# Transformer layer with two attention branches, gated feed-forward and RMS norms

A Trainium2 kernel in raw Bass, and a series of changes to it. Each change is traced through the code, then its result is given.

The kernel runs one transformer layer over 512 rows with explicit semaphores: SP and ScalarE issue the DMAs, TensorE multiplies, ScalarE and VectorE split each operand into high and low parts, and GpSimd does small row work. All weights but gate and up pass through the four-slot ring `raw`, in which unit `u` is loaded, split by ScalarE (`w_hi_done`), split by VectorE (`w_lo_done`) and used by TensorE. The gate and up products use seven block products per double tile, whose weights are held in the three-slot ring `t_raw`; `post_first` and `post_second` combine each of 44 tiles into `gu_out`, and `store_gu` sends it to `gu_mid` in DRAM. The down phase loads tiles back with `load_gu`, eight to a chunk, and adds the products to `x_res`. The mixed rows `x_mix[n]` are spilled to `x_mid` beforehand, so that their on-chip bytes can be reused.

## The inputs

The reference program's inputs, by name, type and shape:

~~~text
x: float32 [1, 512, 2048]
attn_norm: float32 [1, 2048]
w_in: float32 [1, 2048, 4352]
sinks: float32 [1, 16]
out_norm_a: float32 [1, 1024]
out_norm_b: float32 [1, 1024]
w_out: float32 [1, 2048, 2048]
ffn_norm: float32 [1, 2048]
w_gate: float32 [1, 2048, 5632]
w_up: float32 [1, 2048, 5632]
w_down: float32 [1, 5632, 2048]
final_norm: float32 [2048]
~~~

## The kernel

This version passes the check below. Parts that the changes do not touch are left out, as marked.

~~~python
import numpy as np
import concourse.bass as bass
from concourse import mybir
from concourse.alu_op_type import AluOpType as ALU
ACT = mybir.ActivationFunctionType
AX_X = mybir.AxisListType.X
F32 = mybir.dt.float32
F32R = mybir.dt.float32r
BYTES = 4
P = 128
SEQ = 512
D = 2048
DH = 64
HEADS = 16
D_A = HEADS * DH
D_KV = 2 * DH
IN_COLS = 3 * D_A + D_A + 2 * D_KV
FF = 5632
EPS = 1e-6
NT = SEQ // P
KD = D // P
NC = D // SEQ
PAIRS = HEADS // 2
RING = 4
AHEAD = RING - 1
UNIT = 512
WINDOW = 128
BIG = 1.0e30
FLOOR = 3.0e38
U_KVB = 0
U_PAIR = 8
U_OUT = U_PAIR + 16 * PAIRS
U_DOWN = U_OUT + 64
TILES = FF // P
CHUNK = 8
CHUNKS = (TILES - 4) // CHUNK
U_LAST = U_DOWN + 4 * CHUNK * CHUNKS
G_MIX = 8
G_DOWN = G_MIX + NC
TAKEN_MIX = 4 * G_DOWN
TAKEN_DOWN = TAKEN_MIX + 16 * CHUNKS
DOUBLES = KD // 4
QUAD = 7
HALF = SEQ // 2
RING_T = 3
ALL_T = DOUBLES * TILES
LOOP_G = 6
BANK_Q, BANK_K, BANK_V = 0, 1, 4
BANK_S = (2, 3)
BANK_PT, BANK_O = 5, 7
BANK_G = (0, 4, 6, 1)
BANK_X = (2, 3, 5, 7)
BANK_SET = (BANK_G, BANK_X)
START_SPLITS = ([(0, 0), (0, 1)], [(0, 2)], [(0, 3), (1, 0)], [(1, 1)])
FIRST_SQ = 4 * (NC - 1)
LAST = [(t, n) for n in range(NC) for t in (0, 1)] + [(t, n) for t in (2, 3) for n in range(NC)]
LAST_BANK = (0, 4, 6, 1, 2, 3, 5, 7)
PRODUCTS = [(1, 6, 0, 0), (4, 0, 0, 1), (0, 4, 1, 0), (6, 3, 1, 1), (2, 5, 2, 0), (3, 1, 2, 1), (5, 2, 3, 0)]
BOTH, CROSS, OTHER, SPREAD = 0, 1, 2, 3
S_A = [(3, 2, 0, 0, 512, 768), (2, 3, 0, 0, 384, 384), (0, 3, 384, 0, 128, 0), (1, 2, 0, 0, 256, 128)]
S_B = [(0, 2, 0, 0, 128, 0), (1, 2, 128, 0, 256, 128), (2, 3, 0, 128, 256, 384), (3, 3, 256, 256, 256, 640)]
E_A = {b: (e, k0) for b, _, _, k0, _, e in S_A}
E_B = {b: (e, k0) for b, _, _, k0, _, e in S_B}
PT_A = [[(0, (0, 1, 2, 3), 0)], [(1, (1, 2, 3), 0), (3, (3,), 384)], [(2, (2, 3), 0)]]
PT_B = [[(0, (0, 1), 0), (1, (1, 2), 256)], [(2, (2, 3), 0), (3, (3,), 256)]]
ROUNDS = 10
HEAD = [("A", 0, 0), ("A", 1, 3), ("B", 0, 6), ("B", 1, 8)]
def build(nc, x, attn_norm, w_in, sinks, out_norm_a, out_norm_b, w_out, ffn_norm,
# ... lines 69 to 81 left out
    ones = sb("ones", [P, P])
    gains = sb("gains", [P, 2 * KD + 2 * PAIRS])
    sink = sb("sink", [P, HEADS])
    neg_sink = sb("neg_sink", [P, HEADS])
# ... lines 86 to 91 left out
    inv = sb("inv", [P, 8])
    neg_gain = sb("neg_gain", [P, KD])
    r2_sign = sb("r2_sign", [P, NT])
    place_w = spot[0]
# ... lines 96 to 99 left out
    place_x = spot[0]
    h_hi = sb("h_hi", [P, KD, SEQ], F32R)
    place_y = spot[0]
    h_lo = sb("h_lo", [P, KD, SEQ], F32R)
    place_o = spot[0]
    o_t = sb("o_t", [P, 2 * PAIRS, SEQ])
# ... lines 106 to 132 left out
    T_SIZE, RAW_SIZE, S_SIZE = 14336, 9216, 7168
# ... lines 134 to 144 left out
    places_s = [place_s + T_SIZE * j for j in range(4)] + [place_s4, place_s4 + T_SIZE, place_g, place_act2]
    s_hi = [sb(f"s_hi{j}", [P, QUAD, HALF], F32R, at=places_s[j]) for j in range(KD // 2)]
    s_lo = [sb(f"s_lo{j}", [P, QUAD, HALF], F32R, at=places_s[j] + S_SIZE) for j in range(KD // 2)]
    s_raw = sb("s_raw", [P, 9, HALF], at=place_ez)
    places_r = [place_raw0, place_raw1, place_w]
# ... lines 150 to 168 left out
    bank = [nc.alloc_psum_tensor(f"bank{i}", [P, 512], F32) for i in range(8)]
    def sem(name):
        return nc.alloc_semaphore(name)
# ... lines 172 to 175 left out
    consts_loaded, ident_loaded, ones_done, gains_loaded = sem("consts_loaded"), sem("ident_loaded"), sem("ones_done"), sem("gains_loaded")
    xt_ready, xt_hi_done, xt_lo_done = sem("xt_ready"), sem("xt_hi_done"), sem("xt_lo_done")
    sq_done, sq_last_done, total_done, mean_done, inv_done = sem("sq_done"), sem("sq_last_done"), sem("total_done"), sem("mean_done"), sem("inv_done")
    wide_done, rbc_ready, rbc_done = sem("wide_done"), sem("rbc_ready"), sem("rbc_done")
    acc_taken, gains_turned, gains_done = sem("acc_taken"), sem("gains_turned"), sem("gains_done")
# ... lines 181 to 194 left out
    gs_done, silu_done, act_done = sem("gs_done"), sem("silu_done"), sem("act_done")
    x_spilled, x_back = sem("x_spilled"), sem("x_back")
    s_raw_done, s_sum_done, s_hi_done, s_lo_done = sem("s_raw_done"), sem("s_sum_done"), sem("s_hi_done"), sem("s_lo_done")
    t_loaded = [sem(f"t_loaded{r}") for r in range(RING_T)]
    t_sum_done, t_hi_done, t_lo_done, t_used = sem("t_sum_done"), sem("t_hi_done"), sem("t_lo_done"), sem("t_used")
    crossed_done, post_done = sem("crossed_done"), sem("post_done")
    gu_stored = [sem(f"gu_stored{r}") for r in range(2)]
    gu_loaded = [sem(f"gu_loaded{k}") for k in range(CHUNK)]
    neg_gain_done, sign_done = sem("neg_gain_done"), sem("sign_done")
# ... lines 204 to 210 left out
    G_ATTN, G_FFN, G_OUT = 0, KD, 2 * KD
    block = nc.Block()
    block.__enter__()
    def col_in(kind, p):
        return {"q": 0, "k": D_A, "v": 2 * D_A, "qb": 3 * D_A}[kind] + p * P
    def ahead(v4, s):
        return (v4, AHEAD) if s == 0 else (v4 + 1, s - 1)
    def x_bank(k):
        return bank[BANK_X[k % 4]]
    def mix_bank(n, q):
        return bank[BANK_SET[n % 2][q]]
    def last_weights(n, k):
        if n == 0:
            return w_hi[:, k, :], w_lo[:, k, :]
        return last_hi[:, 4 * n + k - 4, :], last_lo[:, 4 * n + k - 4, :]
    def mix_act(k):
        return (act_hi[:, k, :], act_lo[:, k, :]) if k < 4 else (act2_hi[:, k - 4, :], act2_lo[:, k - 4, :])
    def with_bank(blocks, i):
        return max(j for j, b in enumerate(blocks) if b[1] == blocks[i][1]) + 1
    def wait_group(eng, group, t, last_unit):
        if t < NT - 1:
            eng.wait_ge(grp_ready, 3 * group + t + 1)
        else:
            eng.wait_ge(w_used, last_unit + 1)
    def half_banks(gj, which):
        return bank[BANK_SET[gj % 2][which]][:, :].rearrange("p (a c) -> p a c", c=HALF)
    def double_loads(r, g, d):
        for dst, w in ((t_raw[r][:, 0:2, :, :], w_gate2), (t_raw[r][:, 7:9, :, :], w_up2)):
            yield (dst.rearrange("p j q c -> p (j q) c"),
                   w[512 * d:512 * (d + 1), bass.ds(g * P, P)].rearrange("(k p) c -> p k c", p=P))
    @block.sync
    def _(sp):
        def load(u4, s, src, first=False):
            if not first:
                sp.wait_ge(w_lo_done, 4 * u4 - 3 + s)
            dst = raw[:, s, :]
            if len(src.shape) == 3:
                dst = dst.rearrange("p (k c) -> p k c", c=P)
            sp.dma_start(dst, src).then_inc(raw_loaded[s], 16)
        def tall(w, j, col):
            return w[512 * j:512 * (j + 1), bass.ds(col, P)].rearrange("(k p) c -> p k c", p=P)
        sp.dma_start(ident[:, :], c_ident).then_inc(ident_loaded, 16)
        for n in range(2 * NC):
            cols = slice(256 * n, 256 * (n + 1))
            sp.dma_start(x_first[:, :, cols], x2[:, cols].rearrange("(t p) c -> p t c", p=P)).then_inc(x_loaded[n], 16)
            if n % 2:
                load(0, n // 2, tall(w_in2, n // 2, 4 * D_A), first=True)
        for j in range(4):
            load(1, j, tall(w_in2, j, 4 * D_A + D_KV))
        with sp.Fori(0, PAIRS) as p:
            for c, kind in enumerate(("q", "k", "v", "qb")):
                for j in range(4):
                    load(U_PAIR // 4 + 4 * p + c, j, tall(w_in2, j, col_in(kind, p)))
        with sp.Fori(0, 2) as g:
            for n in range(NC):
                for k in range(4):
                    load(U_OUT // 4 + 4 * g + n, k, w_out2[bass.ds(g * 512 + P * k, P), 512 * n:512 * (n + 1)])
        for n in range(NC):
            for k in range(8):
                load((U_OUT + 32 + 8 * n + k) // 4, k % 4, w_out2[D_A + P * k:D_A + P * (k + 1), 512 * n:512 * (n + 1)])
        def load_double(i, j):
            r = j % RING_T
            g, d = LOOP_G * i + j // DOUBLES, j % DOUBLES
            loads = list(double_loads(r, g, d))
            sp.wait_ge(t_lo_done, 24 * i + j - 2)
            for dst, src in loads:
                sp.dma_start(dst, src).then_inc(t_loaded[r], 16)
        def store_gu(i, gj):
            dst = gu_mid[bass.ds(LOOP_G * i + gj, 1), :, :].rearrange("o p c -> p (o c)")
            sp.wait_ge(post_done, 4 * (LOOP_G * i + gj) + 4)
            sp.dma_start(dst, gu_out[gj % 2][:, :, :].rearrange("p a c -> p (a c)")).then_inc(gu_stored[gj % 2], 16)
        sp.wait_ge(w_lo_done, U_DOWN)
        for dst, src in double_loads(2, 0, 2):
            sp.dma_start(dst, src).then_inc(t_loaded[2], 16)
        for j in range(3, 8):
            load_double(0, j)
        with sp.Fori(0, 7) as i:
            for j in range(8, 32):
                load_double(i, j)
                if j % 4 == 2:
                    store_gu(i, j // 4 - 2)
        def load_gu(i, k):
            src = gu_mid[bass.ds(8 * i + k, 1), :, :].rearrange("o p c -> p (o c)")
            if isinstance(i, int) and i < 2:
                sp.wait_ge(gu_stored[k % 2], 16 * (4 * i + k // 2 + 1))
            if not (isinstance(i, int) and i == 0):
                sp.wait_ge(act_lo_done, 16 + 8 * (i - 1) + k + 1)
            sp.dma_start(gu_s[k][:, :, :].rearrange("p a c -> p (a c)"), src).then_inc(gu_loaded[k], 16)
        def load_down(i, s):
            n, k = s // 8, s % 8
            load(U_DOWN // 4 + 8 * i + s // 4, s % 4, w_down2[bass.ds(i * 1024 + P * k, P), 512 * n:512 * (n + 1)])
        load_gu(0, 0)
        sp.wait_ge(t_lo_done, ALL_T - 2)
        for s in range(4):
            load_down(0, s)
        for k in (1, 2):
            sp.wait_ge(t_lo_done, ALL_T - 1)
            load_gu(0, k)
        for k in (3, 4):
            sp.wait_ge(t_lo_done, ALL_T)
            load_gu(0, k)
        store_gu(7, 0)
        sp.wait_ge(t_used, ALL_T)
        for k in (5, 6, 7):
            load_gu(0, k)
        sp.wait_ge(x_spilled, 16 * NC)
        for t in range(NT):
            sp.dma_start(x_res[:, t, :], x_mid[P * t:P * (t + 1), :]).then_inc(x_back, 16)
        for s in range(4, 32):
            load_down(0, s)
            if s == 15:
                store_gu(7, 1)
            if 16 <= s < 24:
                load_gu(1, s - 16)
        for r in range(2):
            sp.wait_ge(gu_stored[r], 16 * TILES // 2)
        with sp.Fori(1, CHUNKS - 1) as i:
            for s in range(32):
                load_down(i, s)
                if 8 <= s < 16:
                    load_gu(i + 1, s - 8)
        for s in range(32):
            load_down(CHUNKS - 1, s)
            if 8 <= s < 12:
                load_gu(CHUNKS, s - 8)
        for n in range(NC):
            for k in range(4):
                load(U_LAST // 4 + n, k, w_down2[FF - 512 + P * k:FF - 512 + P * (k + 1), 512 * n:512 * (n + 1)])
        for t in range(NT - 1):
            sp.wait_ge(scaled, t + 1)
            sp.dma_start(out2[P * t:P * (t + 1), :], x_res[:, t, :]).then_inc(stored, 16)
        sp.wait_ge(scaled, NT)
        sp.dma_start(out2[P * (NT - 1):SEQ, 0:D // 2], x_res[:, NT - 1, 0:D // 2]).then_inc(stored, 16)
        sp.wait_ge(stored, 16 * (NT + 1))
    @block.tensor
    def _(pe):
        def three(out_ap, st_hi, st_lo, mv_hi, mv_lo, start, stop):
            nc.tensor.matmul(out_ap, st_hi, mv_hi, start=start, stop=False, skip_group_check=True)
            nc.tensor.matmul(out_ap, st_hi, mv_lo, start=False, stop=False, skip_group_check=True)
            return nc.tensor.matmul(out_ap, st_lo, mv_hi, start=False, stop=stop, skip_group_check=True)
        def turn_x(k):
            if k >= 4:
                pe.wait_ge(xt_lo_done, k - 3)
            b = x_bank(k)
            for t in range(NT):
                mm = nc.tensor.transpose(b[:, P * t:P * (t + 1)], x_first[:, t, P * k:P * (k + 1)], ident[:, :])
            mm.then_inc(xt_ready, 1)
        def turn_mix(n):
            pe.wait_ge(grp_taken, 4 * (G_MIX + n) + 4)
            for q in range(NT):
                b = mix_bank(n, q)
                for t in range(NT):
                    mm = nc.tensor.transpose(b[:, P * t:P * (t + 1)], x_mix[n][:, t, P * q:P * (q + 1)], ident[:, :])
                mm.then_inc(xt_ready, 1)
        def spread_r(wide, count, b):
            pe.wait_ge(wide_done, count)
            for t in range(NT):
                mm = nc.tensor.matmul(bank[b][:, P * t:P * (t + 1)], wide[:, t, :], ident[:, :], start=True, stop=True)
            mm.then_inc(rbc_ready, 1)
# ... lines 370 to 376 left out
        def wide_products(t, b, ah, al, k, slot, first, last):
            ts = slice(P * t, P * (t + 1))
            nc.tensor.matmul(b[:, :], ah[:, ts], w_hi[:, slot, :], start=first, stop=False, skip_group_check=True)
            nc.tensor.matmul(b[:, :], ah[:, ts], w_lo[:, slot, :], start=False, stop=False, skip_group_check=True)
            return nc.tensor.matmul(b[:, :], al[:, ts], w_hi[:, slot, :], start=False, stop=last, skip_group_check=True)
# ... lines 382 to 419 left out
        def down_unit(i, s):
# ... lines 421 to 425 left out
            for t in range(NT):
                if k == 0 and isinstance(i, int) and i == 0 and n < 2:
                    pe.wait_ge(post_done, 4 * (TILES - 1 + n))
                elif k == 0:
                    pe.wait_ge(grp_taken, 4 * group + t - 7)
# ... lines 431 to 442 left out
        def turn_p(a, h, r):
            kind, _, r0 = HEAD[h]
            if r == 0:
                pe.wait_ge(p_ready, 16 * a + 4 * (h + 1))
            if not (isinstance(a, int) and a == 0 and r0 + r == 0):
                pe.wait_ge(pt_lo_done, ROUNDS * a + r0 + r)
            where = E_A if kind == "A" else E_B
# ... lines 450 to 471 left out
        def turn_v():
            for t in range(NT):
                mm = nc.tensor.transpose(bank[BANK_O][:, P * t:P * (t + 1)], proj[0][:, P * t:P * (t + 1)], ident[:, :])
            return mm
        def attend(s, a, kv):
            first = isinstance(a, int) and a == 0
            if s == 0:
                pe.wait_ge(qa_lo_done, 2 * (a + 1))
# ... lines 480 to 561 left out
        for k in range(8):
# ... lines 563 to 565 left out
            if k == 1:
                pe.wait_ge(gains_loaded, 16)
                nc.tensor.transpose(bank[BANK_Q][:, 0:KD], gain_rows[0:KD, 0:P],
                                    ident[0:KD, 0:KD]).then_inc(gains_turned, 1)
        pe.wait_ge(gains_done, 1)
        for s in range(8):
# ... lines 572 to 579 left out
            if s == 6:
                pe.wait_ge(xt_lo_done, KD)
                spread_r(squares[:, :].rearrange("p (t c) -> p t c", c=P), 1, BANK_PT)
        pe.wait_ge(rbc_done, 1)
# ... lines 584 to 649 left out
    def _(act):
        def split(u4, s, wait_slot=True):
            act.wait_ge(raw_loaded[s], 16 * (u4 + 1))
            if wait_slot:
                act.wait_ge(w_used, 4 * u4 + s - 3)
            nc.scalar.activation(w_hi[:, s, :], raw[:, s, :], ACT.Copy).then_inc(w_hi_done, 1)
        def x_high(k):
            act.wait_ge(xt_ready, k + 1)
            nc.scalar.activation(h_hi[:, k, :], x_bank(k)[:, :], ACT.Copy,
                                 scale=gains[:, G_ATTN + k:G_ATTN + k + 1]).then_inc(xt_hi_done, 1)
        def x_square(src, n, out_ap, before):
            for t in range(NT):
                if before + 4 * n + t > 0:
                    act.wait_ge(sq_done, before + 4 * n + t)
                nc.scalar.activation(out_ap, src[:, t, :], ACT.Square,
                                     accum_out=sums[:, t, n:n + 1]).then_inc(sq_done, 1)
        def q_high(kind, src, count, done):
            act.wait_ge(acc_taken, count)
            for h in range(2):
                own = slice(DH * h, DH * (h + 1))
                nc.scalar.activation(q_both[kind][h][own, :], src[own, :], ACT.Copy).then_inc(done, 1)
        def k_high(count, swap):
            act.wait_ge(acc_taken, count)
            for h in range(2):
                own, to = slice(DH * h, DH * (h + 1)), 1 - h if swap else h
                nc.scalar.activation(k_both["A"][h][DH * to:DH * (to + 1), :], proj[1][own, :],
                                     ACT.Copy).then_inc(ka_hi_done, 1)
        def exps(a, h, blocks, i0):
            kind = HEAD[h][0]
            if i0 == 0 and not (isinstance(a, int) and a == 0 and h < 2):
                act.wait_ge(pt_ready, ROUNDS * a + (-2, 0, 3, 6)[h])
            for i, (b, bk, c0, _, keys, e) in enumerate(blocks):
# ... lines 682 to 691 left out
        def pt_high(a, h, r):
            kind, _, r0 = HEAD[h]
            n = P * sum(len(q) for _, q, _ in (PT_A if kind == "A" else PT_B)[r])
            act.wait_ge(pt_ready, ROUNDS * a + r0 + r + 1)
            if not (isinstance(a, int) and a == 0 and r0 + r < 2):
                act.wait_ge(pv_done, ROUNDS * a + r0 + r - 1)
            nc.scalar.activation(pt_hi[:, (r0 + r) % 2, 0:n], bank[BANK_PT][:, 0:n], ACT.Copy).then_inc(pt_hi_done, 1)
        def o_lower(a, h):
            odd = HEAD[h][1]
            own, other = slice(DH * odd, DH * (odd + 1)), slice(DH * (1 - odd), DH * (2 - odd))
            act.wait_ge(pv_done, ROUNDS * a + (3, 6, 8, 10)[h])
            if not (isinstance(a, int) and a == 0 and h < 2):
                act.wait_ge(o_taken, 4 * a + h - 1)
            nc.scalar.activation(o_low[own, :], bank[BANK_O][other, :], ACT.Copy).then_inc(o_low_done, 1)
        def o_square(a, j):
            act.wait_ge(o_taken, 4 * a + 2 * j + 2)
            if not (isinstance(a, int) and a == 0 and j == 0):
                act.wait_ge(sq_added, 2 * a + j)
            nc.scalar.activation(squares[:, :], o_t[:, bass.ds(PAIRS * j + a, 1), :].rearrange("p o c -> p (o c)"),
                                 ACT.Square).then_inc(o_sq_done, 1)
# ... lines 712 to 728 left out
        def attend(s, a):
            if s == 0 and not (isinstance(a, int) and a == 0):
                o_lower(a - 1, 3)
            if s == 1 and not (isinstance(a, int) and a == 0):
                o_square(a - 1, 1)
            if s == 1:
# ... lines 735 to 767 left out
        def pair(p, a):
            for s in range(16):
# ... lines 770 to 780 left out
                if s == 2 and a is None:
                    kv_high(0)
        act.dma_start(gain_rows[0:KD, 0:P], attn_norm[0, :].rearrange("(k p) -> k p", p=P)).then_inc(gains_loaded, 16)
        act.wait_ge(gains_done, 1)
        for n in range(NC):
# ... lines 786 to 793 left out
        for dst, src in ((dist, c_dist), (lnm, c_lnm), (band, c_band), (slope, c_slope), (sink, sinks[0, :].partition_broadcast(P))):
            act.dma_start(dst[:, :], src).then_inc(consts_loaded, 16)
        for src, r0, n in ((ffn_norm, 0, KD), (out_norm_a, KD, PAIRS), (out_norm_b, KD + PAIRS, PAIRS)):
            act.dma_start(gain_rows[r0:r0 + n, P:2 * P], src[0, :].rearrange("(k p) -> k p", p=P)).then_inc(gains_loaded, 16)
        for s in range(3, 8):
# ... lines 799 to 803 left out
        pair(1, 0)
        with act.Fori(2, 5) as p:
            pair(p, p - 1)
        kv_high(1)
        with act.Fori(5, PAIRS) as p:
            pair(p, p - 1)
        def act_high(g, k):
# ... lines 811 to 816 left out
        def s_high(j):
            act.wait_ge(s_sum_done, 3 * (j + 1))
            nc.scalar.activation(s_hi[j][:, :, :].rearrange("p a c -> p (a c)"),
                                 s_raw[:, 2:9, :].rearrange("p a c -> p (a c)"), ACT.Copy).then_inc(s_hi_done, 1)
        def s_gained(j):
            n, q = j // 2, j % 2
            k = 4 * n + q
            act.wait_ge(xt_ready, KD + k + 3)
            if j > 0:
                act.wait_ge(s_lo_done, j)
# ... lines 827 to 831 left out
        def mix_taken(n):
            act.wait_ge(grp_taken, 4 * (G_MIX + n) + 4)
            x_square(x_mix[n], n, junk[:, :], FIRST_SQ)
            act.dma_start(x_mid[:, 512 * n:512 * (n + 1)].rearrange("(t p) c -> p t c", p=P), x_mix[n][:, :, :]).then_inc(x_spilled, 16)
        def t_high(i, j):
            r = j % RING_T
            act.wait_ge(t_sum_done, 2 * (24 * i + j) + 2)
            if not (isinstance(i, int) and i == 0 and j < RING_T):
                act.wait_ge(t_used, 24 * i + j - 2)
            nc.scalar.activation(t_hi[r][:, :, :, :].rearrange("p a q c -> p (a q c)"),
                                 t_raw[r][:, 1:8, :, :].rearrange("p a q c -> p (a q c)"), ACT.Copy).then_inc(t_hi_done, 1)
        def cross(i, gj):
            b = half_banks(gj, CROSS)
            act.wait_ge(t_used, 4 * (LOOP_G * i + gj) + 4)
            if not (isinstance(i, int) and i == 0 and gj == 0):
                act.wait_ge(post_done, 4 * (LOOP_G * i + gj) - 2)
            nc.scalar.activation(crossed[:, 0:2, :], b, ACT.Copy).then_inc(crossed_done, 1)
# ... lines 849 to 856 left out
                split(*ahead(U_OUT // 4 + 4 * g + s // 4, s % 4))
                if g == 0:
                    if s == 1:
                        for n in range(NC):
                            act.dma_start(x_mix[n][:, :, :],
                                          x2[:, 512 * n:512 * (n + 1)].rearrange("(t p) c -> p t c", p=P)).then_inc(x_again[n], 16)
                    attend(s, PAIRS - 1)
                    if s == 1:
                        q_high("B", proj[1], 4 * PAIRS + 2, qb_hi_done)
                if g == 1 and s == 0:
                    o_lower(PAIRS - 1, 3)
                    o_square(PAIRS - 1, 1)
                if g == 1 and s == 0:
                    act_high(1, 3)
                if s >= 13:
                    act_high(g + 1, s - 13)
        for n in range(NC):
            for k in range(8):
                if 8 * n + k + AHEAD < 32:
                    split(U_OUT // 4 + 8 + 2 * n + (k + AHEAD) // 4, (k + AHEAD) % 4)
                if n == 0 and k == 0:
                    act_high(2, 3)
                if n == 0 and k < 4:
                    act_high(3, k)
                if n == 0:
                    continue
                if k == 1:
                    mix_taken(n - 1)
                if k == 3:
                    s_gained(2 * n - 2)
                if k == 4:
                    s_high(2 * n - 2)
                if k == 5:
                    s_gained(2 * n - 1)
                if k == 6:
                    s_high(2 * n - 1)
                if n == 3 and k == 3:
                    act.wait_ge(x_spilled, 48)
                    act.wait_ge(y_done, 16)
                    act.wait_ge(sq_done, FIRST_SQ + 12)
                    act.wait_ge(xt_ready, KD + 12)
                    for r in range(2):
                        for dst, src in double_loads(r, 0, r):
                            act.dma_start(dst, src).then_inc(t_loaded[r], 16)
        t_high(0, 0)
        t_high(0, 1)
        mix_taken(NC - 1)
        act.wait_ge(w_used, U_DOWN)
        t_high(0, 2)
        s_gained(6)
        s_high(6)
        s_gained(7)
        s_high(7)
        for j in range(3, 8):
            t_high(0, j)
            if j == 6:
                cross(0, 0)
        with act.Fori(0, 7) as i:
            for j in range(8, 32):
                t_high(i, j)
                if j % 4 == 2:
                    cross(i, j // 4 - 1)
        def silu(i, k):
            act.wait_ge(gs_done, 8 * i + k + 1)
            nc.scalar.activation(gu_s[k][:, 0, :], gu_s[k][:, 0, :], ACT.Silu).then_inc(silu_done, 1)
        def down_high(i, k):
            act.wait_ge(act_done, 8 * i + k + 1)
            if isinstance(i, int) and i == 0:
                act.wait_ge(t_used, ALL_T - 2)
            else:
                act.wait_ge(w_used, U_DOWN + 32 * (i - 1) + 24 + k + 1)
            nc.scalar.activation(down_hi[:, k, :], gu_s[k][:, 0, :], ACT.Copy).then_inc(act_hi_done, 1)
        def ahead_down(i, s):
            split(U_DOWN // 4 + 8 * i + (s + AHEAD) // 4, (s + AHEAD) % 4)
        def down(i, next_tiles):
            first = isinstance(i, int) and i == 0
            for s in range(32):
                ahead_down(i, s)
                if s == 0 and not first:
                    down_high(i, CHUNK - 1)
# ... lines 937 to 958 left out
        down(0, CHUNK)
        with act.Fori(1, CHUNKS - 1) as i:
            down(i, CHUNK)
        down(CHUNKS - 1, 4)
        def squares_of(m0, count):
            for m in range(m0, m0 + count):
                t, n = LAST[m]
                act.wait_ge(grp_taken, TAKEN_DOWN + m + 1)
                act.wait_ge(sq_done, FIRST_SQ + 16 + m)
                nc.scalar.activation(junk[:, :], x_res[:, t, 512 * n:512 * (n + 1)], ACT.Square,
                                     accum_out=sums[:, t, n:n + 1]).then_inc(sq_done, 1)
        split(U_LAST // 4, AHEAD)
        done = 0
# ... lines 972 to 985 left out
    def _(dve):
        def split(u4, s):
            dve.wait_ge(w_hi_done, 4 * u4 + s + 1)
            nc.vector.tensor_tensor(w_lo[:, s, :], raw[:, s, :], w_hi[:, s, :].bitcast(F32), ALU.subtract).then_inc(w_lo_done, 1)
        def x_low(k):
            dve.wait_ge(xt_hi_done, k + 1)
            nc.vector.scalar_tensor_tensor(h_lo[:, k, :], x_bank(k)[:, :], gains[:, G_ATTN + k:G_ATTN + k + 1],
                                           h_hi[:, k, :].bitcast(F32), ALU.mult, ALU.subtract).then_inc(xt_lo_done, 1)
        def low_half(dst, src, hi, q, count, done):
            dve.wait_ge(q, count)
            nc.vector.tensor_tensor(dst, src, hi.bitcast(F32), ALU.subtract).then_inc(done, 1)
        def q_low(kind, src, q, count, done):
            dve.wait_ge(q, count)
            for h in range(2):
                own, other = slice(DH * h, DH * (h + 1)), slice(DH * (1 - h), DH * (2 - h))
                b = q_both[kind][h]
                nc.vector.tensor_tensor(b[other, :], src[own, :], b[own, :].bitcast(F32), ALU.subtract).then_inc(done, 1)
        def row_means(count):
            dve.wait_ge(sq_done, FIRST_SQ + 16 * (count - 1))
            nc.vector.tensor_reduce(total[:, :], sums[:, :, :], AX_X, ALU.add).then_inc(total_done, 1)
            dve.wait_ge(total_done, count)
            nc.vector.tensor_scalar(mean[:, 0:NT], total[:, :], 1.0 / D, EPS, ALU.mult, ALU.add).then_inc(mean_done, 1)
        def widen_r(wide, scale):
            for t in range(NT):
                ins = nc.vector.tensor_scalar(wide[:, t, :], ones[:, :], scale[:, t:t + 1], None, ALU.mult)
            ins.then_inc(wide_done, 1)
        def take(dst, b, factor, used):
            dve.wait_ge(w_used, used)
            nc.vector.scalar_tensor_tensor(dst, bank[b][:, :], factor, r_bc[:, :], ALU.mult, ALU.mult).then_inc(acc_taken, 1)
# ... lines 1015 to 1044 left out
        def pt_low(a, h, r):
            kind, _, r0 = HEAD[h]
            n = P * sum(len(q) for _, q, _ in (PT_A if kind == "A" else PT_B)[r])
            buf = (r0 + r) % 2
            low_half(pt_lo[:, buf, 0:n], bank[BANK_PT][:, 0:n], pt_hi[:, buf, 0:n], pt_hi_done, ROUNDS * a + r0 + r + 1, pt_lo_done)
        def take_o(a, h):
            odd = HEAD[h][1]
            own = slice(DH * odd, DH * (odd + 1))
            dve.wait_ge(o_low_done, 4 * a + h + 1)
            nc.vector.tensor_tensor(o_t[own, bass.ds(PAIRS * (h // 2) + a, 1), :].rearrange("p o c -> p (o c)"),
                                    bank[BANK_O][own, :], o_low[own, :], ALU.add).then_inc(o_taken, 1)
# ... lines 1056 to 1062 left out
        def attend(s, a):
            if s == 0:
                if not (isinstance(a, int) and a == 0):
                    take_o(a - 1, 3)
                set_bias(a, 0)
# ... lines 1068 to 1107 left out
        def pair(p, a):
            u = U_PAIR + 16 * p
            for s in range(16):
# ... lines 1111 to 1140 left out
                if s == 15 and a is None:
                    dve.wait_ge(gains_turned, 2)
                    nc.vector.tensor_copy(gains[:, KD:2 * KD + 2 * PAIRS], bank[BANK_PT][:, 0:KD + 2 * PAIRS]).then_inc(gains_done, 1)
                    dve.wait_ge(gains_done, 2)
                    nc.vector.tensor_scalar(neg_gain[:, :], gains[:, G_FFN:G_FFN + KD], -1.0, None, ALU.mult).then_inc(neg_gain_done, 1)
        for kind in "AB":
            for h in range(2):
                rest = slice(DH * (1 - h), DH * (2 - h))
                nc.vector.memset(k_lo[kind][h][rest, :].bitcast(F32), 0.0).then_inc(k_rest_zero, 1)
        dve.wait_ge(gains_turned, 1)
        nc.vector.tensor_copy(gains[:, 0:KD], bank[BANK_Q][:, 0:KD]).then_inc(gains_done, 1)
        dve.wait_ge(gains_done, 1)
        for n in range(NC):
# ... lines 1154 to 1178 left out
        pair(1, 0)
        with dve.Fori(2, 5) as p:
            pair(p, p - 1)
        kv_low(1)
        with dve.Fori(5, PAIRS) as p:
            pair(p, p - 1)
        def act_low(g, k):
            dst, hi = (act_lo, act_hi) if g < 3 else (act2_lo, act2_hi)
            dve.wait_ge(act_hi_done, 4 * g + k + 1)
            nc.vector.scalar_tensor_tensor(dst[:, k, :], o_t[:, 4 * g + k, :],
                                           gains[:, G_OUT + 4 * g + k:G_OUT + 4 * g + k + 1],
                                           hi[:, k, :].bitcast(F32), ALU.mult, ALU.subtract).then_inc(act_lo_done, 1)
# ... lines 1191 to 1198 left out
        def add_mix(n):
            for t in range(NT):
                wait_group(dve, G_MIX + n, t, U_OUT + 32 + 8 * n + 7)
                xt = x_mix[n][:, t, :]
                nc.vector.scalar_tensor_tensor(xt, mix_bank(n, t)[:, :], inv[:, 4 + t:5 + t], xt, ALU.mult, ALU.add).then_inc(grp_taken, 1)
# ... lines 1204 to 1217 left out
        def s_low(j):
            dve.wait_ge(s_hi_done, j + 1)
            nc.vector.tensor_tensor(s_lo[j][:, :, :], s_raw[:, 2:9, :], s_hi[j][:, :, :].bitcast(F32), ALU.subtract).then_inc(s_lo_done, 1)
        def t_sums(i, j):
            r = j % RING_T
            x = t_raw[r][:, :, :, :].rearrange("p a q c -> p a (q c)")
            dve.wait_ge(t_loaded[r], 32 * (8 * i + j // RING_T + 1))
            nc.vector.tensor_tensor(x[:, 2:6, :].rearrange("p (a b) c -> p a b c", b=2),
                                    x[:, 0:9:8, :].unsqueeze(2).broadcast_to([P, 2, 2, HALF]),
                                    x[:, 1:8:6, :].unsqueeze(1).broadcast_to([P, 2, 2, HALF]), ALU.add).then_inc(t_sum_done, 1)
            nc.vector.tensor_tensor(x[:, 6, :], x[:, 7, :], x[:, 1, :], ALU.subtract).then_inc(t_sum_done, 1)
        def t_low(i, j):
            r = j % RING_T
            dve.wait_ge(t_hi_done, 24 * i + j + 1)
            nc.vector.tensor_tensor(t_lo[r][:, :, :, :].rearrange("p a q c -> p (a q c)"),
                                    t_raw[r][:, 1:8, :, :].rearrange("p a q c -> p (a q c)"),
                                    t_hi[r][:, :, :, :].rearrange("p a q c -> p (a q c)").bitcast(F32), ALU.subtract).then_inc(t_lo_done, 1)
        def post_first(i, gj):
            g, z, b = LOOP_G * i + gj, gu_out[gj % 2], half_banks(gj, BOTH)
            dve.wait_ge(t_used, 4 * g + 4)
            dve.wait_ge(crossed_done, 2 * g + 2)
            if not (isinstance(i, int) and i == 0 and gj < 2):
                dve.wait_ge(gu_stored[gj % 2], 16 * (3 * i + gj // 2))
            nc.vector.tensor_tensor(z[:, 0:4:3, :], b, crossed[:, 0:2, :], ALU.subtract).then_inc(post_done, 1)
            nc.vector.tensor_tensor(z[:, 1:3, :], b, crossed[:, 1:3, :], ALU.add).then_inc(post_done, 1)
        def post_second(i, gj):
            g, z = LOOP_G * i + gj, gu_out[gj % 2]
            dve.wait_ge(post_done, 4 * g + 2)
            nc.vector.tensor_tensor(z[:, 1:3, :], half_banks(gj, OTHER), z[:, 1:3, :], ALU.add).then_inc(post_done, 1)
            dve.wait_ge(post_done, 4 * g + 3)
            nc.vector.tensor_tensor(z[:, 1:3, :], half_banks(gj, SPREAD)[:, 0:1, :].broadcast_to([P, 2, HALF]), z[:, 1:3, :],
                                    ALU.add).then_inc(post_done, 1)
# ... lines 1250 to 1278 left out
                    split(U_OUT // 4 + 8 + 2 * n + (k + AHEAD) // 4, (k + AHEAD) % 4)
                if n == 0 and k == 0:
                    act_low(2, 3)
                if n == 0 and k < 4:
                    act_low(3, k)
                if n == 0 and k == 4:
                    add_a(NC - 1)
                    dve.wait_ge(y_done, 16)
                if n == 0:
                    continue
                if k == 0:
                    add_mix(n - 1)
                if k == 3:
                    s_sums(2 * n - 2)
                if k == 4:
                    s_low(2 * n - 2)
                if k == 5:
                    s_sums(2 * n - 1)
                if k == 6:
                    s_low(2 * n - 1)
        t_sums(0, 0)
        t_sums(0, 1)
        t_low(0, 0)
        t_low(0, 1)
        add_mix(NC - 1)
        t_sums(0, 2)
        s_sums(6)
        t_low(0, 2)
        s_low(6)
        s_sums(7)
        t_sums(0, 3)
        s_low(7)
        row_means(2)
        t_low(0, 3)
        t_sums(0, 4)
        dve.wait_ge(inv_done, 3)
        nc.vector.tensor_copy(r2_sign[:, 0:2], inv[:, 0:2]).then_inc(sign_done, 1)
        nc.vector.tensor_scalar(r2_sign[:, 2:4], inv[:, 2:4], -1.0, None, ALU.mult).then_inc(sign_done, 1)
        dve.wait_ge(sign_done, 2)
        dve.wait_ge(x_spilled, 16 * NC)
        widen_r(r2_wide, r2_sign)
        t_sums(0, 5)
        t_low(0, 4)
        dve.wait_ge(rbc_ready, 2)
        nc.vector.tensor_copy(r2_bc[:, :], bank[BANK_X[3]][:, :]).then_inc(rbc_done, 1)
        t_sums(0, 6)
        t_low(0, 5)
        t_sums(0, 7)
        t_low(0, 6)
        post_first(0, 0)
        def six_groups(i):
            for j in range(8, 32):
                t_sums(i, j)
                t_low(i, j - 1)
                if j % 4 == 0:
                    post_second(i, j // 4 - 2)
                if j % 4 == 3:
                    post_first(i, j // 4 - 1)
        six_groups(0)
        with dve.Fori(1, 7) as i:
            six_groups(i)
        t_low(7, 7)
        post_second(7, 0)
        def gate_scaled(i, k):
            dve.wait_ge(gu_loaded[k], 16 * (i + 1))
            nc.vector.tensor_tensor(gu_s[k][:, 0, :], gu_s[k][:, 0, :], r2_bc[:, :], ALU.mult).then_inc(gs_done, 1)
        def gate_times_up(i, k):
            dve.wait_ge(silu_done, 8 * i + k + 1)
            nc.vector.tensor_tensor(gu_s[k][:, 0, :], gu_s[k][:, 0, :], gu_s[k][:, 1, :], ALU.mult).then_inc(act_done, 1)
        def down_low(i, k):
            low_half(down_lo[:, k, :], gu_s[k][:, 0, :], down_hi[:, k, :], act_hi_done, 16 + 8 * i + k + 1, act_lo_done)
        def ahead_down(i, s):
            split(U_DOWN // 4 + 8 * i + (s + AHEAD) // 4, (s + AHEAD) % 4)
        def add_down(i, n, t):
            cols = slice(512 * n, 512 * (n + 1))
            wait_group(dve, G_DOWN + 4 * i + n, t, U_DOWN + 32 * i + 8 * n + 7)
            nc.vector.scalar_tensor_tensor(x_res[:, t, cols], mix_bank(n, t)[:, :], r2_sign[:, t:t + 1], x_res[:, t, cols],
                                           ALU.mult, ALU.add).then_inc(grp_taken, 1)
        def down(i, next_tiles):
            first = isinstance(i, int) and i == 0
            for s in range(32):
                ahead_down(i, s)
                if s == 0 and not first:
                    down_low(i, CHUNK - 1)
                if first and s + 4 < CHUNK:
                    gate_scaled(0, s + 4)
                if first and s + 3 < CHUNK:
                    gate_times_up(0, s + 3)
                if first and s + 2 < CHUNK:
                    down_low(0, s + 2)
                if first and s == 6:
                    post_first(7, 1)
                    post_second(7, 1)
                if first and s == 7:
                    dve.wait_ge(x_back, 16 * NT)
                if s % 8 < 2:
                    for t in (2 * (s % 8), 2 * (s % 8) + 1):
                        if s >= 8:
                            add_down(i, s // 8 - 1, t)
                        elif not first:
# ... lines 1379 to 1397 left out
        down(0, CHUNK)
        with dve.Fori(1, CHUNKS - 1) as i:
            down(i, CHUNK)
        down(CHUNKS - 1, 4)
# ... lines 1402 to 1414 left out
        def finish_mean(t, squares_done):
            dve.wait_ge(sq_done, FIRST_SQ + 16 + squares_done)
            nc.vector.tensor_reduce(total[:, t:t + 1], sums[:, t, :], AX_X, ALU.add).then_inc(total_done, 1)
            dve.wait_ge(total_done, 3 + t)
            nc.vector.tensor_scalar(mean[:, t:t + 1], total[:, t:t + 1], 1.0 / D, EPS, ALU.mult, ALU.add).then_inc(mean_done, 1)
        def finish_rows(t):
            dve.wait_ge(inv_done, 4 + t)
            nc.vector.scalar_tensor_tensor(x_res[:, t, :], x_res[:, t, :], inv[:, t:t + 1], g_fin[:, :],
                                           ALU.mult, ALU.mult).then_inc(scaled, 1)
# ... lines 1424 to 1452 left out
    def _(pool):
        def invert(count, cols):
            pool.wait_ge(mean_done, count)
            nc.gpsimd.tensor_tensor(inv[:, cols], mean[:, cols], half[:, cols], ALU.pow).then_inc(inv_done, 1)
# ... lines 1457 to 1462 left out
        def add_squares(a, j):
            s = sq_sum["AB"[j]][:, :]
            pool.wait_ge(o_sq_done, 2 * a + j + 1)
            nc.gpsimd.tensor_tensor(s, s, squares[:, :], ALU.add).then_inc(sq_added, 1)
        def attend(a):
            if not (isinstance(a, int) and a == 0):
                add_squares(a - 1, 1)
            scale_rows(a, 0)
# ... lines 1471 to 1481 left out
        attend(0)
        with pool.Fori(1, PAIRS) as a:
            attend(a)
        add_squares(PAIRS - 1, 1)
# ... lines 1486 to 1490 left out
def constants():
# ... lines 1492 to 1500 left out
    slope = np.tile(np.concatenate([s[0::2], s[1::2]])[None, :], (P, 1)).astype(np.float32)
    return {"c_dist": dist, "c_lnm": lnm, "c_band": band, "c_slope": np.ascontiguousarray(slope),
            "c_ident": np.eye(P, dtype=np.float32)}
INPUTS = ["x", "attn_norm", "w_in", "sinks", "out_norm_a", "out_norm_b", "w_out", "ffn_norm",
          "w_gate", "w_up", "w_down", "final_norm"]
def kernel(**inputs):
    import concourse.bacc as bacc
    from concourse.bass_utils import run_bass_kernel_spmd
    nc = bacc.Bacc("TRN2", target_bir_lowering=False, num_devices=1)
# ... lines 1510 to 1512 left out
    for name, a in given.items():
        arrays[f"in_{name}"] = a
        args[name] = nc.dram_tensor(f"in_{name}", a.shape, mybir.dt.from_np(a.dtype), kind="ExternalInput").ap()
    args["x_mid"] = nc.dram_tensor("x_mid", (SEQ, D), F32, kind="Internal").ap()
    args["gu_mid"] = nc.dram_tensor("gu_mid", (TILES, P, 2 * SEQ), F32, kind="Internal").ap()
    args["out"] = nc.dram_tensor("out_x", (1, SEQ, D), F32, kind="ExternalOutput").ap()
# ... lines 1519 to 1522 left out
~~~

## The check

Each version is built for the chip and then run in the instruction-level simulator with its race detector on. The run must end, and the outputs must be finite and agree with the reference within bounds. A version can fail by a data race (a PSUM bank conflict among them), a semaphore race, a deadlock, NaN or inf, wrong values, a read of memory that it has not written, or a refusal by the build. The simulator fills memory that was never written with NaN and refuses most reads of bytes that still belong to an earlier tile.

## Change 1, to the kernel above

~~~diff
--- before.py
+++ after.py
@@ -291,8 +291,7 @@
                     store_gu(i, j // 4 - 2)
         def load_gu(i, k):
             src = gu_mid[bass.ds(8 * i + k, 1), :, :].rearrange("o p c -> p (o c)")
-            if isinstance(i, int) and i < 2:
-                sp.wait_ge(gu_stored[k % 2], 16 * (4 * i + k // 2 + 1))
+            sp.wait_ge(gu_stored[k % 2], 16 * (4 * i + k // 2 + 1))
             if not (isinstance(i, int) and i == 0):
                 sp.wait_ge(act_lo_done, 16 + 8 * (i - 1) + k + 1)
             sp.dma_start(gu_s[k][:, :, :].rearrange("p a c -> p (a c)"), src).then_inc(gu_loaded[k], 16)
~~~

The change makes `load_gu` wait on `gu_stored[k % 2]` for every chunk, with the loop register in the threshold, and not just for chunks 0 and 1. Two things are to be checked: whether every threshold up to that of `load_gu(CHUNKS, 3)` is reached by stores that SP issues before the wait, and whether `16 * (4 * i + k // 2 + 1)` counts exactly through the store of tile `8 * i + k`.

Each `store_gu` adds 16 to `gu_stored[gj % 2]`. `LOOP_G` is 6, so the index is the tile's parity. SP issues tiles 0 to 41 in its seven passes, then `store_gu(7, 0)` and `store_gu(7, 1)`: 22 stores per parity, 352 counts. The largest threshold, that of `load_gu(CHUNKS, 3)`, is `16 * (20 + 1 + 1)` = 352. Before the loop where the new waits begin, SP has already passed `sp.wait_ge(gu_stored[r], 16 * TILES // 2)`, also 352, for both semaphores. Every new wait therefore returns at once.

Tile `8 * i + k` is number `4 * i + k // 2 + 1` of its parity; chunk 2 with `k` 0 asks for 144, the nine tiles 0, 2, up to 16. The Trainium skill, "DMA: Bandwidth & Descriptors", warns that two transfers in flight on one semaphore can mix their counts. Here `post_first` for tile `g` waits until all earlier stores of that parity have counted, and `store_gu` for `g` waits for `post_done` `4 * g + 4`. One store per semaphore is in flight, so each threshold counts whole stores.

Verdict: it passes the check.

Result: the version passed the check.

## Change 2, to the kernel above

~~~diff
--- before.py
+++ after.py
@@ -893,8 +893,6 @@
                 if n == 3 and k == 3:
                     act.wait_ge(x_spilled, 48)
                     act.wait_ge(y_done, 16)
-                    act.wait_ge(sq_done, FIRST_SQ + 12)
-                    act.wait_ge(xt_ready, KD + 12)
                     for r in range(2):
                         for dst, src in double_loads(r, 0, r):
                             act.dma_start(dst, src).then_inc(t_loaded[r], 16)
~~~

The change removes ScalarE's waits on `sq_done` and `xt_ready` before it issues the first loads into `t_raw[0]` and `t_raw[1]`. Two things are to be checked: whether the last transposes of `turn_mix(2)` have finished reading any `x_mix` bytes those loads overwrite, and whether the last `ACT.Square` over `x_mix[2]` has completed on any shared bytes before the DMAs write.

`turn_mix(2)` raises `xt_ready` once per `q`, to 25, 26, 27 and 28. `s_gained(4)`, run just before the loads at `n` 3 and `k` 3, waits for `KD + 8 + 3` = 27, the count after `q` 2. With `KD + 12` gone, `xt_ready` no longer vouches for the four transposes of `q` 3.

`mix_taken(2)` runs at `k` 1. Its Squares wait for `sq_done` 20, 21, 22 and 23, so the fourth proves the first three complete, and 24 marks its own end. The spill is issued right behind it without waiting for 24. Of the waits kept, `x_spilled` 48 counts spills only, and `y_done` 16 was already passed by VectorE before `add_mix(0)`. The loads take over bytes of `x_mix[2]`.

The Trainium skill, "PSUM — Partial Sum Buffer", states that a sequencer waits for earlier engine instructions to be dispatched, not completed. ScalarE can thus issue the load into `t_raw[0]` while the Square of `x_mix[2][:, 3, :]` is unfinished: a data race on the shared bytes.

Verdict: it fails with a data race.

Result: the version failed with a data race.

~~~text
RaceCondition: Single-core race (core 0)
WRITE(t_raw0_130) without proper synchronization with prior op READ(x_mix2_108) which is Activation instruction #645, but this WRITE is only synchronized with Activation instructions through #644. The current op is SDMA packets on HWDGE queue of Activation (qActDynamicHW) engines 0,1,2,3,4,5,6,7,8,9,10,11,12,13,14,15 (#16 on engine 0).
Prior Instruction I-8312 : ACT Activation wait:S[sq_done]>=23 out=[dt.float32@junk_142_set:[[512, 128], [1, 512]], dt.float32@sums_57_set+14:[[16, 128], [1, 1]]] in=[dt.float32@x_mix2_108_set+1536:[[2048, 128], [1, 512]], 0, 1, 0] func=ActivationFunctionType.Square  update:S[sq_done]++1
[cut]
~~~

## Change 3, on top of change 1

~~~diff
--- before.py
+++ after.py
@@ -1325,7 +1325,7 @@
         t_sums(0, 7)
         t_low(0, 6)
         post_first(0, 0)
-        def six_groups(i):
+        with dve.Fori(0, 7) as i:
             for j in range(8, 32):
                 t_sums(i, j)
                 t_low(i, j - 1)
@@ -1333,9 +1333,6 @@
                     post_second(i, j // 4 - 2)
                 if j % 4 == 3:
                     post_first(i, j // 4 - 1)
-        six_groups(0)
-        with dve.Fori(1, 7) as i:
-            six_groups(i)
         t_low(7, 7)
         post_second(7, 0)
         def gate_scaled(i, k):
~~~

The change replaces the unrolled `six_groups(0)` and the VectorE loop from 1 with one loop from 0 to 7. Two things are to be checked: whether `post_first`'s `gu_stored` wait, now emitted for `gj` 1 in the first pass too, is satisfiable there, and whether the `t_sums`, `t_low` and `post_second` thresholds at register value 0 match those of the unrolled pass.

In the loop `post_first(i, j // 4 - 1)` runs at `j` 11, 15, up to 31, that is `gj` 1 to 6. With a register `i` the exemption for `gj < 2` no longer applies, so pass 0 waits for `16 * (3 * i + gj // 2)` with `gj` 1: the value is 0, met at once. No earlier store reads `gu_out[1]`, so nothing is left unordered. For `gj` 2 the value is 16, tile 0's store. SP issues it at its `j` 10 after `post_done` 4, which `post_second` reaches at VectorE's `j` 8, before `j` 15. Tile 0's own `post_first(0, 0)` stays outside with integers.

`t_sums`, `t_low` and `post_second` do not test the type of `i`. At register value 0 and `j` 8, `t_sums` asks for 32 * (0 + 2 + 1) = 96, the loads for `j` 2, 5 and 8 in slot 2. `t_low` asks for `t_hi_done` 8, and `post_second` for `post_done` 2 and 3. These equal the unrolled values, and the body keeps its order, so passes 1 to 6 are unchanged.

Verdict: it passes the check.

Result: the version passed the check.
